# A change to a kernel

A Trainium2 kernel in Tile for eight cores. Each change is traced through the code before it is run; then its result is given, and at the end why.

## The inputs

From the reference program:

~~~python
D_MODEL = 1024
BATCH = 1
SEQ = 2048
DEPTH = 1
CHUNK = 64
Q_BLOCK = 2 * CHUNK
N_META = 16
HEAD_DIM = 64
SB_HEADS = 8
SB_WIDTH = SB_HEADS * HEAD_DIM
LRU_WIDTH = D_MODEL - SB_WIDTH
LRU_BLOCKS = 8
LRU_BLOCK_DIM = LRU_WIDTH // LRU_BLOCKS
LRU_C = 8.0
LRU_CONV = 4
D_FF = 2816
FFN_CONV = 3
IN_COLS = 3 * SB_WIDTH + 2 * LRU_WIDTH
EPS = 1e-6
kernel_name = "hymba_stickbreak_rglru_convffn"
_drawn_inputs = setup_float32
def setup_float32(seed: int = 0) -> dict:
    key = jax.random.key(0)
    ks = jax.random.split(key, 24)
    f32 = jnp.float32
    def nrm(k, shape, scale):
        return jax.random.normal(k, shape, f32) * scale
    a8 = jax.random.uniform(ks[12], (DEPTH, LRU_WIDTH), f32, 0.9, 0.999)
    a_base = a8 ** (1.0 / LRU_C)
    lru_lambda = jnp.log(a_base) - jnp.log1p(-a_base)
    return {
        "x": nrm(ks[0], (BATCH, SEQ, D_MODEL), 1.0),
        "meta_tokens": nrm(ks[1], (N_META, D_MODEL), 1.0),
        "norm1_g": 1.0 + nrm(ks[2], (DEPTH, D_MODEL), 0.01),
        "w_in": nrm(ks[3], (DEPTH, D_MODEL, IN_COLS), D_MODEL ** -0.5),
        "q_norm_g": 1.0 + nrm(ks[4], (DEPTH, HEAD_DIM), 0.01),
        "k_norm_g": 1.0 + nrm(ks[5], (DEPTH, HEAD_DIM), 0.01),
        "conv_w": nrm(ks[6], (DEPTH, LRU_CONV, LRU_WIDTH), LRU_CONV ** -0.5),
        "conv_b": nrm(ks[7], (DEPTH, LRU_WIDTH), 0.01),
        "w_rg_a": nrm(ks[8], (DEPTH, LRU_BLOCKS, LRU_BLOCK_DIM, LRU_BLOCK_DIM), LRU_BLOCK_DIM ** -0.5),
        "b_rg_a": nrm(ks[9], (DEPTH, LRU_WIDTH), 0.01),
        "w_rg_i": nrm(ks[10], (DEPTH, LRU_BLOCKS, LRU_BLOCK_DIM, LRU_BLOCK_DIM), LRU_BLOCK_DIM ** -0.5),
        "b_rg_i": nrm(ks[11], (DEPTH, LRU_WIDTH), 0.01),
        "lru_lambda": lru_lambda,
        "w_out": nrm(ks[13], (DEPTH, D_MODEL, D_MODEL), D_MODEL ** -0.5),
        "norm2_g": 1.0 + nrm(ks[14], (DEPTH, D_MODEL), 0.01),
        "w_ffn_in": nrm(ks[15], (DEPTH, D_MODEL, 2 * D_FF), D_MODEL ** -0.5),
        "ffn_conv_w": nrm(ks[16], (DEPTH, FFN_CONV, 2 * D_FF), FFN_CONV ** -0.5),
        "ffn_conv_b": nrm(ks[17], (DEPTH, 2 * D_FF), 0.01),
        "w_ffn_out": nrm(ks[18], (DEPTH, D_FF, D_MODEL), D_FF ** -0.5),
    }
def setup_float32(seed=0):
    import zlib
    import numpy as np
    out = dict(_drawn_inputs(seed))
    spreads = {}
    factors = {'norm1_g': 8.0,
     'q_norm_g': 51.186,
     'k_norm_g': 45.778,
     'b_rg_a': 47.665,
     'b_rg_i': 37.288,
     'norm2_g': 41.292,
     'ffn_conv_b': 40.565,
     'conv_b': 7.113}
    for name, (base, spread) in spreads.items():
        noise = np.random.default_rng([zlib.crc32(name.encode()), seed]).standard_normal(out[name].shape)
        drawn = base * np.exp(spread * noise) if base else spread * noise
        out[name] = __import__('jax').numpy.asarray(drawn.astype(out[name].dtype))
    for name, factor in factors.items():
        out[name] = (out[name] * factor).astype(out[name].dtype)
    return out
def setup_inputs():
    return {k: jnp.asarray(v).astype(jnp.bfloat16) for k, v in setup_float32(0).items()}
~~~

## The kernel

This version passes the check below.

~~~python
import heapq
import concourse.bass as bass
import concourse.tile as tile
from concourse import mybir
from concourse.libnrt import PhysicalAddress, get_dma_mask_from_physical, logical_to_physical_core_id
F32 = mybir.dt.float32
BF = mybir.dt.bfloat16
AF = mybir.ActivationFunctionType
OP = mybir.AluOpType
RG = [list(range(8))]
EPS = 1e-6
ALL = ("core_a", "core_b", "hbm")
NB = 17
FIRST = 1040
NFF = 22
def input_shard_spec():
    return {
        "conv_w": (None, None, ALL),
        "conv_b": (None, ALL),
        "w_rg_a": (None, ALL, None, None),
        "b_rg_a": (None, ALL),
        "w_rg_i": (None, ALL, None, None),
        "b_rg_i": (None, ALL),
        "lru_lambda": (None, ALL),
    }
class Bank:
    def __init__(self):
        self.t, self.eng = 0.0, None
class Slots:
    def __init__(self, tiles, banks=None):
        self.tiles = tiles
        self.free = list(range(len(tiles)))
        self.banks = banks or [None] * len(tiles)
class Op:
    def __init__(self, eng, dur, fn, deps, prio, lat, acq, n, use):
        self.eng, self.dur, self.fn, self.prio, self.lat, self.acq, self.n = eng, dur, fn, prio, lat, acq, n
        self.deps = [d for d in deps if d is not None]
        self.use = use
        self.succ = []
        self.rel = []
        self.tile = self.slot = None
        self.nrel = 0
        self.t0 = self.t1 = None
class Gate:
    def __init__(self, slots, op):
        self.slots, self.op = slots, op
class Sched:
    X = 0.11
    BIAS = 1.0
    WAIT = 1.2
    def __init__(self):
        self.ops = []
        self.marks = {}
    def add(self, eng, dur, fn, deps=(), prio=0, lat=0.0, acq=None, rel=(), use=()):
        o = Op(eng, dur, fn, deps, prio, lat, acq, len(self.ops), use)
        self.ops.append(o)
        for a in rel:
            if a is not None:
                a.nrel += 1
                o.rel.append(a)
        return o
    def flex(self, durs, fn, *args, **kw):
        o = self.add("*", durs, None, *args, **kw)
        o.fn = lambda: fn(o.eng)
        return o
    def at(self, t):
        return self.add(None, t, None)
    def run(self):
        for o in self.ops:
            o.left = len(o.deps)
            o.ready = 0.0
            for d in o.deps:
                d.succ.append(o)
        ev = []
        engs = {}
        cnt = [0]
        def push(t, kind, o):
            cnt[0] += 1
            heapq.heappush(ev, (t, cnt[0], kind, o))
        def avail(o, t):
            if o.eng is None:
                push(t + o.dur, "done", o)
                return
            for i, e in enumerate(o.dur if isinstance(o.dur, dict) else (o.eng,)):
                engs.setdefault(e, [0.0, [], e])
                heapq.heappush(engs[e][1], (o.prio, o.n, o))
        def backlog(o, e, t):
            if not isinstance(o.dur, dict):
                return True
            first = next(iter(o.dur))
            if e[2] == first:
                return True
            f = engs[first]
            w = max(0.0, f[0] - t)
            for _, _, q in f[1]:
                if q is not o and q.t0 is None and (q.prio, q.n) < (o.prio, o.n):
                    w += q.dur if not isinstance(q.dur, dict) else q.dur[first]
            return w + o.dur[first] > self.BIAS * o.dur[e[2]] + self.WAIT
        def take(o, e, t):
            bs = [b for b in (u.slot[0].banks[u.slot[1]] for u in o.use) if b]
            if any(b.eng != e and b.t > t + 1e-9 for b in bs):
                return False
            if o.acq is not None:
                for p in o.acq if isinstance(o.acq, (list, tuple)) else [o.acq]:
                    if isinstance(p, Gate):
                        if p.op.t1 is None or p.op.t1 > t:
                            continue
                        p = p.slots
                    ok = [i for i in p.free if not p.banks[i] or p.banks[i].eng == e or p.banks[i].t <= t + 1e-9]
                    if ok:
                        p.free.remove(ok[0])
                        o.slot = (p, ok[0])
                        o.tile = p.tiles[ok[0]]
                        if p.banks[ok[0]]:
                            bs.append(p.banks[ok[0]])
                        break
                else:
                    return False
            d = o.dur[e] if isinstance(o.dur, dict) else o.dur
            for b in bs:
                b.t, b.eng = max(b.t, t + d), e
            return True
        for o in self.ops:
            if not o.left:
                push(0.0, "avail", o)
        order = []
        while ev:
            t = ev[0][0]
            while ev and ev[0][0] <= t + 1e-9:
                _, _, kind, o = heapq.heappop(ev)
                if kind == "avail":
                    avail(o, t)
                elif kind == "done":
                    for a in o.rel:
                        a.nrel -= 1
                        if a.nrel == 0:
                            a.slot[0].free.append(a.slot[1])
                    for s in o.succ:
                        s.left -= 1
                        s.ready = max(s.ready, t + (0.05 if s.eng == o.eng else self.X) + o.lat)
                        if s.left == 0:
                            push(max(t, s.ready), "avail", s)
            for e in engs.values():
                if e[0] > t + 1e-9 or not e[1]:
                    continue
                skipped = []
                while e[1]:
                    x = heapq.heappop(e[1])
                    o = x[2]
                    if o.t0 is not None:
                        continue
                    if backlog(o, e, t) and take(o, e[2], t):
                        if isinstance(o.dur, dict):
                            o.eng, o.dur = e[2], o.dur[e[2]]
                        o.t0, o.t1 = t, t + o.dur
                        e[0] = o.t1
                        order.append(o)
                        push(o.t1, "done", o)
                        push(o.t1, "wake", None)
                        break
                    skipped.append(x)
                for x in skipped:
                    heapq.heappush(e[1], x)
        stuck = [o for o in self.ops if o.eng is not None and o.t0 is None]
        assert not stuck, f"{len(stuck)} operations were never started"
        return order
def pe_t(cols):
    return cols / 2050.0 + 0.03
def act_t(n, psum=True, ptr=0):
    return n / 1200.0 + (0.051 if psum else 0.093) + 0.093 * ptr
def dve_t(n, c=1.0):
    return n * c / 960.0 + 0.07
def pool_t(n):
    return n * 2.56 / 1200.0 + 0.13
def kernel(tc, ins, outs):
    nc = tc.nc
    out = outs[0]
    V, S, G, PE, Q = nc.vector, nc.scalar, nc.gpsimd, nc.tensor, nc.sync
    x, meta, w_in = ins["x"], ins["meta_tokens"], ins["w_in"]
    pid = nc.partition_id()
    pools = []
    def pool(name, bufs=1, space=None):
        cm = tc.tile_pool(name=name, bufs=bufs, **({"space": space} if space else {}))
        p = cm.__enter__()
        pools.append(cm)
        return p
    cst = pool("cst")
    ar = pool("ar")
    off = [0]
    def arena(shape, dt, name, bufs=1):
        n = 1
        for v in shape[1:]:
            n *= v
        n = (n * (4 if dt == F32 else 2) + 31) // 32 * 32
        o = off[0]
        off[0] += n * bufs
        if bufs == 1:
            return lambda: ar.tile(shape, dt, name=name, tag=name, bufs=1, offset=o)
        return lambda: [ar.tile(shape, dt, name=f"{name}{i}", tag=f"{name}{i}", bufs=1, offset=o + i * n)
                        for i in range(bufs)]
    a_xT = arena([128, 8, NB * 128], BF, "xT")
    a_wg = arena([128, 8, 320], BF, "wg")
    a_par_r = arena([44, 5, 128], BF, "par_r")
    a_gq_b = arena([128, 2, 64], BF, "gq_b")
    a_g1r = arena([8, 128], BF, "g1r")
    a_st = arena([128, 8], F32, "st", 4)
    a_rr = arena([128, 3], F32, "rr", 4)
    a_jg = arena([128, 128], BF, "jg")
    a_jk = arena([128, 128], BF, "jk")
    a_pk = arena([128, 6, 64], BF, "pk", 4)
    a_kn = arena([128, 64], F32, "kn", 4)
    size0 = off[0]
    off[0] = 0
    a_r, a_a, a_th, a_u = [arena([128, FIRST], F32, n) for n in ("r", "a", "th", "u")]
    a_xcb, a_ii, a_b, a_yb, a_gy, a_h = [arena([128, FIRST], BF, n) for n in ("xcb", "ii", "b", "yb", "gy", "h")]
    off[0] = 0
    a_hT = arena([128, 8, 130], F32, "hT")
    a_hb, a_sq, a_hn = [arena([128, 8, 130], BF, n) for n in ("hb", "sq", "hn")]
    a_r2 = arena([128, 130], F32, "r2")
    a_A = arena([128, NFF, 128], BF, "A")
    a_t0, a_t1 = [arena([128, 128], F32, n, 4) for n in ("t0", "t1")]
    a_sg, a_ug = [arena([128, 128], F32, n, 3) for n in ("sg", "ug")]
    a_fo = arena([128, 1024], BF, "fo")
    a_w2 = arena([128, 2, 512], BF, "w2", 11)
    off[0] = max(off[0], size0)
    evo = off[0]
    a_T = arena([128, 3, NB * 128], BF, "T")
    a_P = arena([128, 513], F32, "P", 4)
    off[0] = evo
    a_EV = arena([128, 8, 1024], BF, "EV")
    mmp = pool("mm", 1, bass.MemoryType.PSUM)
    def banks(n):
        return [Bank() for _ in range(n)]
    mm = Slots([mmp.tile([128, 512], F32, name=f"mm{i}") for i in range(3)], banks(3))
    zs = Slots([mmp.tile([128, 512], F32, name=f"z{i}") for i in range(2)], banks(2))
    WTt = [mmp.tile([128, 512], F32, name=f"WT{i}") for i in range(2)]
    wbanks = banks(2)
    wts = Slots([t[:].bitcast(BF) for t in WTt], wbanks)
    O4 = mmp.tile([128, 4, 64], F32, name="O4")
    os_ = Slots([O4[:, i, :] for i in range(4)], banks(1) * 4)
    wg = a_wg()
    xT = a_xT()
    g1r = a_g1r()
    lam = cst.tile([128, 1], BF, name="lam")
    with nc.allow_non_contiguous_dma(reason="small per-channel parameters"):
        for hf in range(2):
            G.dma_start(out=lam[64 * hf:64 * hf + 64, :], in_=ins["lru_lambda"][0:1, :].rearrange("o c -> c o"))
    G.dma_start(out=g1r[:], in_=ins["norm1_g"][0, :].rearrange("(k p) -> k p", p=128))
    for i in range(5):
        S.dma_start(out=wg[:, :, i * 64:(i + 1) * 64],
                    in_=w_in[0, :, bass.ds(pid * 64 + i * 512, 64)].rearrange("(k p) c -> p k c", p=128))
    V.memset(xT[:, :, 0:112], 0.0)
    Q.dma_start_transpose(out=xT[:, :, 112:128], in_=meta[:, :])
    w1 = cst.tile([128, 8, 5632], BF, name="w1")
    for a, b in ((0, 256), (256, 512), (512, 1024), (1024, 1536), (1536, 2048)):
        Q.dma_start_transpose(out=xT[:, :, 128 + a:128 + b], in_=x[0, a:b, :])
        if a >= 1024:
            k = (a - 1024) // 128
            Q.dma_start(out=w1[:, k:k + 4, 1792:2816], in_=x[0, a:b, :].rearrange("(b p) d -> p b d", p=128))
    gq_b = a_gq_b()
    G.dma_start(out=gq_b[:, 0, :], in_=ins["q_norm_g"][0:1, :].to_broadcast([128, 64]))
    G.dma_start(out=gq_b[:, 1, :], in_=ins["k_norm_g"][0:1, :].to_broadcast([128, 64]))
    ident = cst.tile([128, 128], BF, name="ident")
    G.memset(ident[:], 1.0)
    G.affine_select(out=ident[:], in_=ident[:], compare_op=OP.is_equal, fill=0.0, base=0,
                    pattern=[[-1, 128]], channel_multiplier=1)
    maskneg = cst.tile([128, 128], BF, name="maskneg")
    G.memset(maskneg[:], 0.0)
    G.affine_select(out=maskneg[:], in_=maskneg[:], compare_op=OP.is_gt, fill=-1e30, base=0,
                    pattern=[[-1, 128]], channel_multiplier=1)
    onesb = cst.tile([128, 128], BF, name="onesb")
    V.memset(onesb[:], 1.0)
    mhalf = cst.tile([128, 3], F32, name="mhalf")
    V.memset(mhalf[:], -0.5)
    identm = cst.tile([128, 128], BF, name="identm")
    V.tensor_scalar(out=identm[:], in0=ident[:], scalar1=1.0 / 1024, scalar2=None, op0=OP.mult)
    epsb = cst.tile([128, 1], F32, name="epsb")
    V.memset(epsb[:], EPS)
    par_r = a_par_r()
    V.memset(par_r[:], 0.0)
    lp_b = cst.tile([128, 8], BF, name="lp_b")
    wa_b = cst.tile([128, 2, 128], BF, name="wa_b")
    V.memset(wa_b[:], 0.0)
    with nc.allow_non_contiguous_dma(reason="small per-channel parameters"):
        G.dma_start(out=lp_b[0:64, 0:4], in_=ins["conv_w"][0].rearrange("t c -> c t"))
        for n, nm in enumerate(("conv_b", "b_rg_a", "b_rg_i")):
            G.dma_start(out=lp_b[0:64, 4 + n:5 + n], in_=ins[nm][0:1, :].rearrange("o c -> c o"))
        for n, nm in enumerate(("w_rg_a", "w_rg_i")):
            G.dma_start(out=wa_b[0:64, n, 0:64], in_=ins[nm][0, 0])
    for t in range(3):
        Q.dma_start(out=par_r[:, t, :], in_=ins["ffn_conv_w"][0, t, :].rearrange("(k p) -> k p", p=128))
    Q.dma_start(out=par_r[:, 3, :], in_=ins["ffn_conv_b"][0, :].rearrange("(k p) -> k p", p=128))
    Q.dma_start(out=par_r[0:8, 4, :], in_=ins["norm2_g"][0, :].rearrange("(k p) -> k p", p=128))
    wo = cst.tile([128, 8, 1024], BF, name="wo")
    pre = nc.dram_tensor("pre", [16, 2, 1024], BF)
    XH = cst.tile([128, 1024], BF, name="XH")
    XO = [cst.tile([128, 1024], BF, name=f"XO{h}") for h in range(2)]
    V.memset(XH[:], 0.0)
    Q.dma_start(out=pre[0, :, :], in_=meta[14:16, :])
    Q.dma_start(out=pre[1:16, :, :], in_=x[0].rearrange("(s p) d -> s p d", p=128)[0:15, 126:128, :])
    for hf in range(2):
        Q.dma_start(out=wo[hf * 64:hf * 64 + 64, :, :],
                    in_=ins["w_out"][0, hf * 512:hf * 512 + 512, :].rearrange("(r p) d -> p r d", p=64))
    for h in range(2):
        Q.dma_start(out=XH[2 * h:2 * h + 2, :], in_=pre[bass.ds(pid + 8 * h, 1), :, :].rearrange("o t d -> (o t) d"))
        Q.dma_start(out=XO[h][:], in_=x[0, bass.ds(pid * 128 + 1024 * h, 128), :])
    wf = ins["w_ffn_in"][0].rearrange("(k p) c -> p k c", p=128)
    def load_w1(q):
        c0, c1 = (0, 768, 1408, 2048)[q], (768, 1408, 2048, 2816)[q]
        for s in range(2):
            Q.dma_start(out=w1[:, :, s * 2816 + c0:s * 2816 + c1], in_=wf[:, :, s * 2816 + c0:s * 2816 + c1])
    sp8 = cst.tile([128, 3], F32, name="sp8")
    S.activation(out=sp8[:, 0:1], in_=lam[:], func=AF.Softplus, scale=-1.0)
    S.activation(out=sp8[:, 1:2], in_=sp8[:, 0:1], func=AF.Copy, scale=-8.0)
    S.activation(out=sp8[:, 2:3], in_=sp8[:, 0:1], func=AF.Copy, scale=-16.0)
    S.activation(out=sp8[:, 0:1], in_=sp8[:, 0:1], func=AF.Copy, scale=8.0)
    warm = cst.tile([128, 1], F32, name="warm")
    S.activation(out=warm[:], in_=sp8[:, 0:1], func=AF.Sigmoid)
    load_w1(0)
    load_w1(1)
    g1_ps = wts.tiles[0][:, 0:8]
    PE.transpose(g1_ps, g1r[:], ident[0:8, 0:8])
    g1 = cst.tile([128, 8], F32, name="g1")
    V.tensor_copy(out=g1[:], in_=g1_ps)
    gqk = cst.tile([128, 64], F32, name="gqk")
    V.tensor_tensor(out=gqk[:], in0=gq_b[:, 0, :], in1=gq_b[:, 1, :], op=OP.mult)
    for k in range(8):
        V.tensor_scalar(out=wg[:, k, :], in0=wg[:, k, :], scalar1=g1[:, k:k + 1], scalar2=None, op0=OP.mult)
    T = a_T()
    VV = cst.tile([128, NB, 64], BF, name="VV")
    SB = [cst.tile([128, 8, 130], BF, name=f"SB{h}") for h in range(2)]
    RV = [cst.tile([128, 8, 130], BF, name=f"RV{h}") for h in range(2)]
    BBt = [cst.tile([128, 513], F32, name=f"BB{i}") for i in range(3)]
    for t in BBt:
        V.memset(t[:, 512:513], 1.0)
    BBs = Slots(BBt)
    Ps = Slots(a_P())
    ws_ = Slots([cst.tile([128, 512], BF, name=f"wq{i}") for i in range(3)])
    wss = Slots([cst.tile([128, 4, 128], BF, name=f"wqs{i}") for i in range(3)])
    OBt = [cst.tile([128, 128], BF, name=f"OB{i}") for i in range(2)]
    for t in OBt:
        V.memset(t[:], 0.0)
    OBs = Slots(OBt)
    par = cst.tile([128, 5, 44], F32, name="par")
    lp = cst.tile([128, 8], F32, name="lp")
    dcv = cst.tile([128, 2, 4, 128], BF, name="dcv")
    dsh = cst.tile([128, 2, 128], BF, name="dsh")
    sc = Sched()
    ENG = {"DVE": V, "POOL": G}
    def copy(e, o, i):
        if e == "ACT":
            S.copy(out=o, in_=i)
        else:
            ENG[e].tensor_copy(out=o, in_=i)
    add, at, flex = sc.add, sc.at, sc.flex
    T_W = at(10.5)
    T_P = at(22.0)
    T_par = at(36.0)
    T_x = {b: at((10.5, 10.5, 10.5, 10.5, 10.5, 14.5, 14.5, 14.5, 14.5, 18.0, 18.0, 18.0, 18.0, 25.0, 25.0, 25.0,
                  25.0)[b]) for b in range(NB)}
    T_n = {b: at(21.5 if b < 13 else 28.5) for b in range(9, NB)}
    T_w1 = [at(45.5), at(53.0)]
    T_wo = at(36.0)
    def f_lp():
        V.tensor_copy(out=lp_b[64:128, 0:7], in_=lp_b[0:64, 0:7])
        V.tensor_copy(out=wa_b[64:128, :, 64:128], in_=wa_b[0:64, :, 0:64])
        V.tensor_copy(out=lp[:, 0:7], in_=lp_b[:, 0:7])
        V.memset(dcv[:], 0.0)
        V.memset(dsh[:], 0.0)
        for q in range(2):
            for k in range(4):
                V.tensor_scalar(out=dcv[0:64, q, k, 64 * q:64 * q + 64], in0=ident[0:64, 0:64], scalar1=lp[0:64, k:k + 1],
                                scalar2=None, op0=OP.mult)
            V.tensor_copy(out=dsh[64:128, q, 64 * q:64 * q + 64], in_=ident[64:128, 64:128])
    o_lp = add("DVE", 2.0, f_lp, [T_P], prio=180)
    o_sp = None
    o_pt = add("PE", 0.3, lambda: [PE.transpose(o_pt.tile[:, 44 * t:44 * t + 44], par_r[:, t, :], ident[0:44, 0:44])
                                   for t in range(5)], [T_par], prio=180, acq=wts)
    o_par = add("DVE", 0.3, lambda: V.tensor_copy(out=par[:], in_=o_pt.tile[:, 0:220].rearrange("p (t c) -> p t c", t=5)),
                [o_pt], prio=180, rel=[o_pt], use=[o_pt])
    sts, rrs, pks, kns = [Slots(a()) for a in (a_st, a_rr, a_pk, a_kn)]
    jg, jk = a_jg(), a_jk()
    jx = [RV[h][:].rearrange("p s c -> p (s c)")[:, 0:1024] for h in range(2)]
    def xn(b):
        return w1[:, b - 9, 1792:2816]
    done_T, done_V, sq_ops = {}, {}, []
    def stage_a(b):
        p = 100 + b
        bs = slice(b * 128, b * 128 + 128)
        def f_mm():
            gr = mmo.tile
            for k in range(8 if b <= 8 else 0):
                PE.matmul(gr[:, 0:128], lhsT=xT[:, k, bs], rhs=xT[:, k, bs], start=(k == 0), stop=(k == 7))
            for k in range(8):
                PE.matmul(gr[:, 128:448], lhsT=xT[:, k, bs], rhs=wg[:, k, :], start=(k == 0), stop=(k == 7))
        mmo = add("PE", pe_t(3584 if b <= 8 else 2560), f_mm, [T_W, T_x[b]], prio=p, acq=mm)
        def pp(a, e):
            return mmo.tile[:, 128 + a:128 + e]
        def f_ss(e):
            if b <= 8:
                V.scalar_tensor_tensor(out=jg[:], in0=mmo.tile[:, 0:128], scalar=1.0, in1=identm[:], op0=OP.mult,
                                       op1=OP.mult, accum_out=so.tile[:, 0:1])
            elif e == "ACT":
                S.activation(out=jx[0], in_=xn(b), func=AF.Square, scale=1.0 / 32, accum_out=so.tile[:, 0:1])
            else:
                V.scalar_tensor_tensor(out=jx[1], in0=xn(b), scalar=1.0 / 1024, in1=xn(b), op0=OP.mult,
                                       op1=OP.mult, accum_out=so.tile[:, 0:1])
        if b <= 8:
            so = flex({"DVE": dve_t(128)}, f_ss, [mmo], prio=p, acq=sts, use=[mmo])
        else:
            so = flex({"ACT": 1.05, "DVE": dve_t(1024)}, f_ss, [T_n[b]], prio=p - 1, acq=sts)
            sq_ops.append(so)
        so2 = add("DVE", 0.07, lambda: V.tensor_scalar(out=so.tile[:, 4:5], in0=so.tile[:, 0:1], scalar1=EPS,
                                                       scalar2=None, op0=OP.add), [so], prio=p)
        def f_sq():
            S.activation(out=jk[:, 0:64], in_=pp(0, 64), func=AF.Square, scale=0.125, accum_out=so.tile[:, 1:2])
            S.activation(out=jk[:, 64:128], in_=pp(64, 128), func=AF.Square, scale=0.125,
                         accum_out=so.tile[:, 2:3])
        sq = add("ACT", 0.4, f_sq, [so, mmo], prio=p, use=[mmo])
        s3 = add("DVE", 0.07, lambda: V.scalar_tensor_tensor(
            out=so.tile[:, 5:7], in0=so.tile[:, 4:5].to_broadcast([128, 2]), scalar=EPS, in1=so.tile[:, 1:3],
            op0=OP.mult, op1=OP.add), [so2, sq], prio=p)
        rr = add("POOL", 0.85, lambda: G.tensor_tensor(out=rr.tile[:], in0=so.tile[:, 4:7], in1=mhalf[:], op=OP.pow),
                 [s3], prio=p, acq=rrs, rel=[so])
        kn = add("DVE", dve_t(64) + 0.06, lambda: V.scalar_tensor_tensor(
            out=kn.tile[:], in0=pp(64, 128), scalar=rr.tile[:, 2:3], in1=gqk[:], op0=OP.mult, op1=OP.mult),
            [rr], prio=p, acq=kns, use=[mmo])
        kh = add("DVE", 0.1, lambda: V.tensor_copy(out=kh.tile[:, 0, :], in_=kn.tile[:]), [kn], prio=p, acq=pks)
        kl = add("POOL", 0.28, lambda: G.tensor_tensor(out=kh.tile[:, 1, :], in0=kn.tile[:], in1=kh.tile[:, 0, :],
                                                       op=OP.subtract), [kh], prio=p, rel=[kn])
        qo = add("ACT", 0.5, lambda: [
            S.activation(out=kh.tile[:, 2:4, :], in_=pp(0, 64).unsqueeze(1).to_broadcast([128, 2, 64]),
                         func=AF.Copy, scale=rr.tile[:, 1:2]),
            S.activation(out=kh.tile[:, 4:6, :], in_=pp(192, 320), func=AF.Copy, scale=rr.tile[:, 0:1])],
            [rr, kh], prio=p, use=[mmo])
        vo = add("DVE", dve_t(64) + 0.06, lambda: V.tensor_scalar(
            out=VV[:, b, :], in0=pp(128, 192), scalar1=rr.tile[:, 0:1], scalar2=None, op0=OP.mult), [rr], prio=p, use=[mmo])
        fin = add(None, 0.0, None, [qo, vo], rel=[mmo, rr])
        tp = add("PE", pe_t(384), lambda: [PE.transpose(tp.tile[:, i * 128:i * 128 + 128],
                                                        kh.tile[:, 2 * i:2 * i + 2, :], ident[:]) for i in range(3)],
                 [kl, qo], prio=p, acq=wts, rel=[kh])
        done_T[b] = flex({"ACT": act_t(384), "DVE": dve_t(384)},
                         lambda e: copy(e, T[:, :, bs], tp.tile[:, 0:384].rearrange("p (i c) -> p i c", i=3)), [tp], use=[tp], prio=p, rel=[tp])
        done_V[b] = vo
    sb_done = [[], []]
    last = {}
    def attention(j, p):
        chunks = []
        hi = j
        while hi >= 0:
            lo = max(0, hi - 3)
            chunks.append((lo, hi))
            hi = lo - 1
        prev = {"sc": None, "av": None, "o": None}
        for lo, hi in chunks:
            chunk(j, lo, hi, p, prev)
        o, av = prev["o"], prev["av"]
        ob = flex({"ACT": act_t(64), "DVE": dve_t(64)}, lambda e: copy(e, ob.tile[:, 0:64], o.tile), [av], prio=p, acq=OBs,
                  rel=[o], use=[o])
        ot = add("PE", pe_t(128), lambda: PE.transpose(ot.tile[:, 0:128], ob.tile[:], ident[:]), [ob], prio=p, acq=wts,
                 rel=[ob])
        def f_sb(e):
            if j > 0:
                copy(e, SB[(j - 1) // 8][0:64, (j - 1) % 8, 2:130], ot.tile[0:64, 0:128])
            if j < 16:
                copy(e, SB[j // 8][0:64, j % 8, 0:2], ot.tile[0:64, 126:128])
        sb = flex({"ACT": 0.3, "DVE": 0.3}, f_sb, [ot], prio=p, rel=[ot], use=[ot])
        sc.marks[f"att{j}"] = sb
        if j <= 8:
            sb_done[0].append(sb)
        sb_done[1].append(sb)
    def chunk(j, lo, hi, p, prev):
        nb = hi - lo + 1
        c0, c1 = lo * 128, (hi + 1) * 128
        s0 = 112 if (lo == 0 and j > 0) else c0
        n = c1 - s0
        f0 = 512 - n
        diag = hi == j
        def f_qk():
            z = qk.tile
            PE.matmul(z[:, 0:nb * 128], lhsT=T[:, 1, j * 128:j * 128 + 128], rhs=T[:, 0, c0:c1], start=True,
                      stop=not diag)
            if diag:
                PE.matmul(z[:, (nb - 1) * 128:nb * 128], lhsT=ident[:], rhs=maskneg[:], start=False, stop=True)
        qk = add("PE", pe_t(nb * 128 + (128 if diag else 0)), f_qk, [done_T[b] for b in range(lo, hi + 1)] + [done_T[j], last.get("qk")],
                 prio=p, acq=zs)
        sg = add("ACT", act_t(n), lambda: S.activation(out=sg.tile[:, f0:512], in_=qk.tile[:, s0 - c0:c1 - c0],
                                                       func=AF.Sigmoid, scale=-0.125), [qk, last.get("sg")], prio=p, acq=BBs, rel=[qk], use=[qk])
        psc = prev["sc"]
        def f_sc():
            B, P = sg.tile, so.tile
            V.tensor_tensor_scan(out=P[:, f0:513][:, ::-1], data0=B[:, f0:513][:, ::-1], data1=B[:, f0:513][:, ::-1],
                                 initial=(1.0 if psc is None else psc.tile[:, psc.f0:psc.f0 + 1]),
                                 op0=OP.mult, op1=OP.bypass)
        so = add("DVE", dve_t(n, 2) + 0.04, f_sc, [sg, psc, last.get("so")], prio=p, acq=Ps, rel=[sg, psc])
        so.f0 = f0
        last.update(qk=qk, sg=sg, so=so)
        def f_df(e):
            w = df.tile
            if s0 != c0:
                ENG[e].memset(w[:, 0:112], 0.0)
            ENG[e].tensor_tensor(out=w[:, s0 - c0:c1 - c0], in0=so.tile[:, f0 + 1:513], in1=so.tile[:, f0:512],
                            op=OP.subtract)
        df = flex({"POOL": pool_t(n) + 0.05, "DVE": dve_t(n) + 0.05}, f_df, [so], prio=p, acq=ws_, rel=[so])
        tr = add("PE", pe_t(nb * 128), lambda: [PE.transpose(tr.tile[:, i * 128:i * 128 + 128], df.tile[:, i * 128:(i + 1) * 128], ident[:])
                                                for i in range(nb)], [df], prio=p, acq=wts, rel=[df])
        cp = flex({"ACT": act_t(nb * 128), "DVE": dve_t(nb * 128)},
                  lambda e: copy(e, cp.tile[:, 0:nb, :],
                                 tr.tile[:, 0:nb * 128].rearrange("p (b t) -> p b t", t=128)), [tr], use=[tr], prio=p,
                 acq=wss, rel=[tr])
        first = prev["o"] is None
        def f_av():
            o = prev["o"].tile
            for i in reversed(range(nb)):
                PE.matmul(o, lhsT=cp.tile[:, i, :], rhs=VV[:, lo + i, :], start=(lo + i == j), stop=(lo + i == 0))
        av = add("PE", pe_t(nb * 64), f_av, [cp, last.get("av")] + [done_V[b] for b in range(lo, hi + 1)], prio=p,
                 acq=os_ if first else None, rel=[cp], use=[] if first else [prev["o"]])
        if first:
            prev["o"] = av
        prev["av"], prev["sc"] = av, so
        last["av"] = av
    def lru(p):
        yb, u, r, a, th, b, ii, xcb, gy, h = [f() for f in (a_yb, a_u, a_r, a_a, a_th, a_b, a_ii, a_xcb, a_gy, a_h)]
        dT = [done_T[b_] for b_ in range(NB)]
        gts, ys, us = [], [], []
        for c0, c1 in ((0, 512), (512, 1024), (1024, FIRST)):
            g, y, uu = lru_chunk(c0, c1, p, dT, xcb, r, ii, yb, u)
            gts += g
            ys.append(y)
            us.append(uu)
        def f_exp():
            S.activation(out=th[:], in_=r[:], func=AF.Tanh, scale=sp8[:, 0:1])
            S.activation(out=a[:], in_=r[:], func=AF.Exp, scale=sp8[:, 1:2])
            S.activation(out=r[:], in_=r[:], func=AF.Exp, scale=sp8[:, 2:3])
        ex = add("ACT", 3 * act_t(FIRST, False, 1) + 1.3, f_exp, gts + [o_sp], prio=p - 100)
        b2 = add("DVE", dve_t(FIRST), lambda: V.scalar_tensor_tensor(out=th[:], in0=r[:], scalar=1.0, in1=th[:],
                                                                     op0=OP.add, op1=OP.mult), [ex], prio=p - 100)
        sq = add("ACT", act_t(FIRST, False) + 2.6, lambda: S.activation(out=b[:], in_=th[:], func=AF.Sqrt), [b2],
                 prio=p - 100)
        ix = flex({"POOL": pool_t(FIRST), "DVE": dve_t(FIRST, 0.5)}, lambda e: ENG[e].tensor_tensor(
            out=ii[:], in0=ii[:], in1=xcb[:], op=OP.mult), gts, prio=p)
        ib = add("DVE", dve_t(FIRST, 0.5), lambda: V.tensor_tensor(out=ii[:], in0=ii[:], in1=b[:], op=OP.mult),
                 [ix, sq], prio=p - 100)
        s1 = add("DVE", dve_t(FIRST, 2), lambda: V.tensor_tensor_scan(
            out=h[0:64, :], data0=a[0:64, :], data1=ii[0:64, :], initial=0.0, op0=OP.mult, op1=OP.add),
            [ib], prio=p - 100)
        g2 = add("DVE", dve_t(FIRST), lambda: V.scalar_tensor_tensor(out=u[:], in0=u[:], scalar=1.0 / 0.044715,
                                                                     in1=yb[:], op0=OP.add, op1=OP.mult), ys + us, prio=p)
        g4 = add("ACT", act_t(FIRST, False), lambda: S.activation(out=gy[:], in_=u[:], func=AF.Sigmoid,
                                                                  scale=1.5957691216057308 * 0.044715), [g2], prio=p)
        g5 = flex({"POOL": pool_t(FIRST), "DVE": dve_t(FIRST, 0.5)}, lambda e: ENG[e].tensor_tensor(
            out=gy[:], in0=gy[:], in1=yb[:], op=OP.mult), [g4], prio=p)
        def f_s0():
            V.tensor_tensor(out=SB[0][64:128, :, 2:130], in0=gy[0:64, 16:1040].rearrange("p (s c) -> p s c", c=128),
                            in1=h[0:64, 16:1040].rearrange("p (s c) -> p s c", c=128), op=OP.mult)
            V.tensor_tensor(out=SB[0][64:128, 0, 0:2], in0=gy[0:64, 14:16], in1=h[0:64, 14:16], op=OP.mult)
            V.tensor_copy(out=SB[0][64:128, 1:8, 0:2], in_=SB[0][64:128, 0:7, 128:130])
        sb_done[0].append(add("DVE", dve_t(1024, 0.5) + 0.2, f_s0, [g5, s1], prio=p - 100))
        sc.marks.update(ex=ex, b2=b2, sq=sq, s1=s1, g5=g5, s0=sb_done[0][-1])
        hin = cst.tile([128, 1], BF, name="hin")
        hc = add("DVE", 0.07, lambda: V.tensor_copy(out=hin[64:128, :], in_=h[0:64, FIRST - 1:FIRST]), [s1],
                 prio=p + 100)
        s2 = add("DVE", dve_t(FIRST, 2), lambda: V.tensor_tensor_scan(
            out=h[64:128, :], data0=a[64:128, :], data1=ii[64:128, :], initial=hin[64:128, :], op0=OP.mult,
            op1=OP.add), [hc], prio=p + 100)
        def f_s1():
            V.tensor_tensor(out=SB[1][64:128, :, 2:130], in0=gy[64:128, 0:1024].rearrange("p (s c) -> p s c", c=128),
                            in1=h[64:128, 0:1024].rearrange("p (s c) -> p s c", c=128), op=OP.mult)
            V.tensor_copy(out=SB[1][64:128, 1:8, 0:2], in_=SB[1][64:128, 0:7, 128:130])
            V.tensor_copy(out=SB[1][64:128, 0, 0:2], in_=SB[0][64:128, 7, 128:130])
        s1d = add("DVE", dve_t(1024, 0.5) + 0.2, f_s1, [s2, g5, sb_done[0][-1]], prio=p + 100)
        sb_done[1].append(s1d)
        return s1d
    def lru_chunk(c0, c1, p, dT, xcb, r, ii, yb, u):
        n = c1 - c0
        nh = 2 if c0 < 1024 else 1
        def f_cv():
            for q in range(nh):
                for k in range(4):
                    PE.matmul(cv.tile[:, 0:n], lhsT=dcv[:, q, k, :],
                              rhs=T[:, 2, 109 + 1040 * q + c0 + k:109 + 1040 * q + c1 + k],
                              start=(q == 0 and k == 0), stop=(q == nh - 1 and k == 3))
        cv = add("PE", pe_t(4 * nh * n), f_cv, dT + [o_lp], prio=p, acq=mm)
        c1o = add("ACT", act_t(n, True, 1), lambda: S.activation(
            out=xcb[:, c0:c1], in_=cv.tile[:, 0:n], func=AF.Identity, bias=lp[:, 4:5]), [cv], prio=p, rel=[cv], use=[cv])
        res = []
        for i, dst in ((0, r), (1, ii)):
            res.append(lru_gate(i, dst, c0, n, p, c1o, xcb))
        yo = add("PE", pe_t(nh * n), lambda: [PE.matmul(
            yo.tile[:, 0:n], lhsT=dsh[:, q, :], rhs=T[:, 2, 112 + 1040 * q + c0:112 + 1040 * q + c1], start=(q == 0),
            stop=(q == nh - 1)) for q in range(nh)], dT + [o_lp], prio=p + 10, acq=mm)
        y1 = flex({"ACT": act_t(n), "DVE": dve_t(n)}, lambda e: copy(e, yb[:, c0:c1], yo.tile[:, 0:n]), [yo],
                  prio=p + 10, use=[yo])
        u1 = add("ACT", act_t(n), lambda: S.activation(out=u[:, c0:c1], in_=yo.tile[:, 0:n], func=AF.Square), [yo],
                 prio=p + 10, use=[yo])
        add(None, 0, None, [y1, u1], rel=[yo])
        sc.marks.setdefault("cv", cv)
        return res, y1, u1
    def lru_gate(i, dst, c0, n, p, c1o, xcb):
        gp = add("PE", pe_t(n), lambda: PE.matmul(gp.tile[:, 0:n], lhsT=wa_b[:, i, :], rhs=xcb[:, c0:c0 + n], start=True,
                                                  stop=True), [c1o], prio=p, acq=mm)
        return add("ACT", act_t(n, True, 1), lambda: S.activation(out=dst[:, c0:c0 + n], in_=gp.tile[:, 0:n],
                                                                  func=AF.Sigmoid, bias=lp[:, 5 + i:6 + i]), [gp],
                   prio=p, rel=[gp], use=[gp])
    cms = {}
    def f_enter(key, so):
        cm = tc.collective(replica_groups=RG, shared_outs=[so], sems=1)
        cms[key] = (cm, cm.__enter__())
    def f_send(key, dst, src, **kw):
        cm, cc = cms[key]
        (recv,) = cc.sems
        inc = cc.remote_dma_broadcast_einops(dst, src, remote_sem=recv, **kw)
        cc.wait_inc(recv, inc, acquire=[dst])
        cm.__exit__(None, None, None)
    def f_enter_out(h):
        cm = tc.collective(replica_groups=RG, shared_outs=[EV[:]], sems=2, stream=f"out{h}")
        cms[h] = (cm, cm.__enter__())
    def f_send_out(h, d, fo):
        cm, cc = cms[h]
        recv = cc.sems[d]
        ds_ = slice(d * 512, d * 512 + 512)
        for arm in tc.SwitchCoreId([mybir.EngineType.Pool]):
            rank = arm.logical % 8
            base = arm.logical - rank
            dst = logical_to_physical_core_id(base, arm.node_id_4)
            pa = PhysicalAddress.from_phys(dst, node_id=arm.node_id_4)
            cc.remote_dma(EV[:, rank, ds_], fo[:, ds_], remote_sem=recv, pid=pa.pnc, routing_id=pa.rid,
                          dma_engine_mask=get_dma_mask_from_physical(arm.pa.phys, dst))
            if rank == 0:
                n = sum(bin(get_dma_mask_from_physical(logical_to_physical_core_id(base + r, arm.node_id_4),
                                                       dst)).count("1") for r in range(8))
                cc.wait_inc(recv, n, acquire=[EV[:, :, ds_]])
        if d == 1:
            cm.__exit__(None, None, None)
    def ffn_tiles():
        d = {}
        d["hT"], d["hb"], d["sq"], d["hn"], d["r2"], d["A"], d["fo"] = a_hT(), a_hb(), a_sq(), a_hn(), a_r2(), a_A(), a_fo()
        for k, f in (("t0", a_t0), ("t1", a_t1), ("sg", a_sg), ("ug", a_ug), ("w2", a_w2)):
            d[k] = Slots(f())
        return d
    def ffn(h, p, arr, banks, D, prev):
        hT, hb, sq, hn, r2, A, fo = [D[k] for k in ("hT", "hb", "sq", "hn", "r2", "A", "fo")]
        sqs, hns, hbs = [], [], []
        def m_op(m):
            ms = slice(m * 128, (m + 1) * 128)
            def f():
                ps = o.tile
                for r in range(8):
                    if r == 7:
                        PE.matmul(ps[:, 0:2], lhsT=XH[:, ms], rhs=ident[:, 2 * h:2 * h + 2], start=False, stop=False)
                        PE.matmul(ps[:, 2:130], lhsT=XO[h][:, ms], rhs=ident[:], start=False, stop=False)
                    PE.matmul(ps[:, 0:130], lhsT=wo[:, r, ms], rhs=RV[h][:, r, :], start=(r == 0), stop=(r == 7))
            o = add("PE", pe_t(1200), f, [arr, T_wo], prio=p, acq=banks)
            cp = add("DVE", dve_t(130), lambda: V.tensor_copy(out=hT[:, m, :], in_=o.tile[:, 0:130]), [o] + prev["in"],
                     prio=p, use=[o])
            s = add("ACT", act_t(130), lambda: S.activation(out=sq[:, m, :], in_=o.tile[:, 0:130], func=AF.Square), [cp],
                    prio=p, rel=[o], use=[o])
            b = add("POOL", 0.3, lambda: G.tensor_copy(out=hb[:, m, :], in_=hT[:, m, :]), [cp] + prev["out"], prio=p)
            sqs.append(s)
            hbs.append(b)
            hns.append(cp)
        for m in range(8):
            m_op(m)
        ss = add("PE", pe_t(1040), lambda: [PE.matmul(ss.tile[:, 0:130], lhsT=onesb[:], rhs=sq[:, m, :], start=(m == 0),
                                                      stop=(m == 7)) for m in range(8)], sqs, prio=p, acq=banks)
        q1 = add("ACT", act_t(130) + 2.6, lambda: S.activation(out=r2[:], in_=ss.tile[:, 0:130], func=AF.Sqrt,
                                                               scale=1.0 / 1024, bias=epsb[:]), [ss], prio=p - 500,
                 rel=[ss], use=[ss])
        q2 = add("DVE", 1.2, lambda: V.reciprocal(out=r2[:], in_=r2[:]), [q1], prio=p - 500)
        hn_o = [add("DVE", dve_t(130) + 0.06, lambda m=m: V.scalar_tensor_tensor(
            out=hn[:, m, :], in0=hT[:, m, :], scalar=par[:, 4, m:m + 1], in1=r2[:], op0=OP.mult, op1=OP.mult),
            [q2, o_par] + prev["in"], prio=p) for m in range(8)]
        w2o, A_o, in_ops = {}, [], []
        def w2_op(d, q):
            o = add("SP", 0.75, lambda: Q.dma_start(
                out=o.tile[:], in_=ins["w_ffn_out"][0, q * 256:(q + 1) * 256, d * 512:(d + 1) * 512].rearrange(
                    "(i p) c -> p i c", p=128)), [arr if h == 0 else prev["w2go"]], prio=p + q + 11 * d, lat=2.3,
                acq=D["w2"])
            w2o[d, q] = o
        for d in range(2):
            for q in range(NFF // 2):
                w2_op(d, q)
        def cv_op(i, s):
            ch = s * NFF + i
            w1c = T_w1[0 if i < 6 else 1 if i < 11 else 2 if i < 16 else 3]
            o = add("PE", pe_t(1040), lambda: [PE.matmul(o.tile[:, 0:130], lhsT=w1[:, k, ch * 128:(ch + 1) * 128],
                                                         rhs=hn[:, k, :], start=(k == 0), stop=(k == 7))
                                               for k in range(8)], hn_o + [w1c], prio=p + 20 + i, acq=banks)
            in_ops.append(o)
            t0 = add("ACT", act_t(128, True, 2), lambda: S.activation(
                out=t0.tile[:], in_=o.tile[:, 2:130], func=AF.Identity, scale=par[:, 2, ch:ch + 1],
                bias=par[:, 3, ch:ch + 1]), [o], prio=p + 20 + i, acq=D["t0"], use=[o])
            def f1():
                V.scalar_tensor_tensor(out=t0.tile[:], in0=o.tile[:, 1:129], scalar=par[:, 1, ch:ch + 1], in1=t0.tile[:],
                                       op0=OP.mult, op1=OP.add)
                V.scalar_tensor_tensor(out=t1.tile[:], in0=o.tile[:, 0:128], scalar=par[:, 0, ch:ch + 1], in1=t0.tile[:],
                                       op0=OP.mult, op1=OP.add)
            t1 = add("DVE", 0.44, f1, [t0], prio=p + 20 + i, acq=D["t1"], rel=[o, t0], use=[o])
            return t1
        def pair(i):
            u, g = cv_op(i, 0), cv_op(i, 1)
            s = add("ACT", act_t(128, False), lambda: S.activation(out=s.tile[:], in_=g.tile[:], func=AF.Sigmoid), [g],
                    prio=p + 20 + i, acq=D["sg"])
            m = add("POOL", pool_t(128), lambda: G.tensor_tensor(out=m.tile[:], in0=u.tile[:], in1=g.tile[:],
                                                                 op=OP.mult), [u, g], prio=p + 20 + i, acq=D["ug"])
            add(None, 0, None, [m, s], rel=[u, g])
            A_o.append(flex({"POOL": pool_t(128), "DVE": dve_t(128)}, lambda e: ENG[e].tensor_tensor(
                out=A[:, i, :], in0=m.tile[:], in1=s.tile[:], op=OP.mult), [m, s] + prev["out"],
                           prio=p + 20 + i, rel=[m, s]))
        for i in range(NFF):
            pair(i)
        res = []
        def out_i(i, d, po):
            def f():
                ps = po[0].tile
                PE.matmul(ps[:], lhsT=A[:, i, :], rhs=w2o[d, i // 2].tile[:, i % 2, :], start=(i == 0),
                          stop=(i == NFF - 1))
                if i == 0:
                    for m in range(4):
                        PE.matmul(ps[:, m * 128:(m + 1) * 128], lhsT=hb[:, d * 4 + m, 2:130], rhs=ident[:],
                                  start=False, stop=False)
            o = add("PE", pe_t(512 + (512 if i == 0 else 0)), f, [A_o[i], w2o[d, i // 2], po[-1] if po else None] + hbs
                    + (in_ops[-4:] if i == 0 else []),
                    prio=p + 60 + i + 30 * d, acq=banks if i == 0 else None, rel=[w2o[d, i // 2]],
                    use=po[:1])
            po.append(o)
        pos = [[], []]
        for d in range(2):
            for i in range(NFF):
                out_i(i, d, pos[d])
        outs_ = [o for po in pos for o in po]
        for d in range(2):
            res.append(add("ACT", act_t(512), lambda d=d: S.copy(out=fo[:, d * 512:(d + 1) * 512], in_=pos[d][0].tile[:]),
                           [pos[d][-1]] + prev["sent"], prio=p - 500, rel=[pos[d][0]], use=pos[d][:1]))
        en = add("POOL", 0.3, lambda: f_enter_out(h), [prev["ev"], hn_o[-1]] + prev["arr1"], prio=p - 600)
        sd, dmas = [], []
        for d in range(2):
            sd.append(add("POOL", 0.3, lambda d=d: f_send_out(h, d, fo), [res[d], en] + sd[-1:], prio=p - 600, lat=2.7))
            ev = add(None, 0, None, [sd[d]])
            dmas.append(add("SP", 0.6, lambda d=d: Q.dma_start(
                out=out[0, 1024 * h:1024 * h + 1024, d * 512:d * 512 + 512].rearrange("(s p) c -> p s c", p=128),
                in_=EV[:, :, d * 512:d * 512 + 512]), [ev], prio=p + 99, lat=5.0))
        ev = add(None, 0, None, dmas)
        return {"in": in_ops, "out": outs_, "w2go": outs_[-1], "ev": ev, "sent": sd, "arr1": [], "sd": sd[1], "end": ev}
    for b in range(NB):
        stage_a(b)
    for q in (2, 3):
        T_w1.append(add("SP", 7.0, lambda q=q: load_w1(q), sq_ops + T_w1[1:2], prio=0, lat=2.0))
    for j in range(9):
        attention(j, 200 + 10 * j)
    lru(150)
    en0 = add("POOL", 0.3, lambda: f_enter("x0", RV[0][:]), [done_T[16]], prio=0)
    sd0 = add("POOL", 0.5, lambda: f_send("x0", RV[0][:], SB[0][:], rearrange="R p S c -> S p R c"), sb_done[0] + [en0],
              prio=0, lat=3.5)
    arr0 = add(None, 0, None, [sd0])
    for j in range(9, NB):
        attention(j, 200 + 10 * j)
    en1 = add("POOL", 0.3, lambda: f_enter("x1", RV[1][:]), [arr0], prio=0, lat=3.0)
    sd1 = add("POOL", 0.5, lambda: f_send("x1", RV[1][:], SB[1][:], rearrange="R p S c -> S p R c"), sb_done[1] + [en1],
              prio=0, lat=3.5)
    arr1 = add(None, 0, None, [sd1])
    D = ffn_tiles()
    EV = a_EV()
    o_ev = add("POOL", 3.6, lambda: G.memset(EV[:], 0.0), [last["sg"], last["so"], last["av"]], prio=5000)
    ga = [Gate(zs, last["sg"]), Gate(Slots(WTt, wbanks), last["av"])]
    st = ffn(0, 1000, arr0, [mm, ga[0]], D, {"in": [], "out": [], "sent": [], "arr1": [arr1], "ev": o_ev})
    st1 = ffn(1, 2000, arr1, [mm, zs, ga[1]], D, st)
    sc.marks.update({"A8": done_T[8], "A16": done_T[16], "x0": sd0, "x1": sd1, "o0": st["sd"], "o1": st1["sd"], "end": st1["end"]})
    order = sc.run()
    with tc.manual_schedule():
        for o in order:
            if o.fn is not None:
                o.fn()
    for cm in reversed(pools):
        cm.__exit__(None, None, None)
~~~

## The check

Each version is built for the chip and then run in the instruction-level simulator with its race detector on. The run must end, and the outputs must be finite and agree with the reference within bounds. A version can fail by a data race, a semaphore race, a deadlock, NaN or inf, wrong values, a read of memory that it has not written, or a refusal by the build. The simulator fills memory that was never written with NaN and refuses most reads of bytes that still belong to an earlier tile. Tile gives a tile its slot at its first write; tiles of one tag take their slots in the order in which the code first writes them, while other ready work may be reordered; a deadlock over slots is found when the kernel is built.

## Change 1, to the kernel above

~~~diff
--- before.py
+++ after.py
@@ -218,7 +218,7 @@
     a_hb, a_sq, a_hn = [arena([128, 8, 130], BF, n) for n in ("hb", "sq", "hn")]
     a_r2 = arena([128, 130], F32, "r2")
     a_A = arena([128, NFF, 128], BF, "A")
-    a_t0, a_t1 = [arena([128, 128], F32, n, 4) for n in ("t0", "t1")]
+    a_t0, a_t1 = [arena([128, 128], F32, n, 7) for n in ("t0", "t1")]
     a_sg, a_ug = [arena([128, 128], F32, n, 3) for n in ("sg", "ug")]
     a_fo = arena([128, 1024], BF, "fo")
     a_w2 = arena([128, 2, 512], BF, "w2", 11)
@@ -226,6 +226,13 @@
     evo = off[0]
     a_T = arena([128, 3, NB * 128], BF, "T")
     a_P = arena([128, 513], F32, "P", 4)
+    off[0] = evo
+    bbo = off[0]
+    a_BB = arena([128, 513], F32, "BB", 3)
+    a_wq = arena([128, 512], BF, "wq", 3)
+    off[0] = bbo
+    a_A1 = arena([128, NFF, 128], BF, "A1")
+    a_hb1 = arena([128, 8, 130], BF, "hb1")
     off[0] = evo
     a_EV = arena([128, 8, 1024], BF, "EV")
     mmp = pool("mm", 1, bass.MemoryType.PSUM)
@@ -330,12 +337,12 @@
     VV = cst.tile([128, NB, 64], BF, name="VV")
     SB = [cst.tile([128, 8, 130], BF, name=f"SB{h}") for h in range(2)]
     RV = [cst.tile([128, 8, 130], BF, name=f"RV{h}") for h in range(2)]
-    BBt = [cst.tile([128, 513], F32, name=f"BB{i}") for i in range(3)]
+    BBt = a_BB()
     for t in BBt:
         V.memset(t[:, 512:513], 1.0)
     BBs = Slots(BBt)
     Ps = Slots(a_P())
-    ws_ = Slots([cst.tile([128, 512], BF, name=f"wq{i}") for i in range(3)])
+    ws_ = Slots(a_wq())
     wss = Slots([cst.tile([128, 4, 128], BF, name=f"wqs{i}") for i in range(3)])
     OBt = [cst.tile([128, 128], BF, name=f"OB{i}") for i in range(2)]
     for t in OBt:
@@ -632,6 +639,8 @@
                 cc.wait_inc(recv, n, acquire=[EV[:, :, ds_]])
         if d == 1:
             cm.__exit__(None, None, None)
+    def late_tiles():
+        return {"A": a_A1(), "hb": a_hb1()}
     def ffn_tiles():
         d = {}
         d["hT"], d["hb"], d["sq"], d["hn"], d["r2"], d["A"], d["fo"] = a_hT(), a_hb(), a_sq(), a_hn(), a_r2(), a_A(), a_fo()
@@ -655,7 +664,7 @@
                      prio=p, use=[o])
             s = add("ACT", act_t(130), lambda: S.activation(out=sq[:, m, :], in_=o.tile[:, 0:130], func=AF.Square), [cp],
                     prio=p, rel=[o], use=[o])
-            b = add("POOL", 0.3, lambda: G.tensor_copy(out=hb[:, m, :], in_=hT[:, m, :]), [cp] + prev["out"], prio=p)
+            b = add("POOL", 0.3, lambda: G.tensor_copy(out=hb[:, m, :], in_=hT[:, m, :]), [cp], prio=p)
             sqs.append(s)
             hbs.append(b)
             hns.append(cp)
@@ -674,7 +683,7 @@
         def w2_op(d, q):
             o = add("SP", 0.75, lambda: Q.dma_start(
                 out=o.tile[:], in_=ins["w_ffn_out"][0, q * 256:(q + 1) * 256, d * 512:(d + 1) * 512].rearrange(
-                    "(i p) c -> p i c", p=128)), [arr if h == 0 else prev["w2go"]], prio=p + q + 11 * d, lat=2.3,
+                    "(i p) c -> p i c", p=128)), [arr if h == 0 else prev["w2go"]], prio=(p if h else min(PO, 1060)) + q + 11 * d, lat=2.3,
                 acq=D["w2"])
             w2o[d, q] = o
         for d in range(2):
@@ -690,12 +699,12 @@
             t0 = add("ACT", act_t(128, True, 2), lambda: S.activation(
                 out=t0.tile[:], in_=o.tile[:, 2:130], func=AF.Identity, scale=par[:, 2, ch:ch + 1],
                 bias=par[:, 3, ch:ch + 1]), [o], prio=p + 20 + i, acq=D["t0"], use=[o])
-            def f1():
-                V.scalar_tensor_tensor(out=t0.tile[:], in0=o.tile[:, 1:129], scalar=par[:, 1, ch:ch + 1], in1=t0.tile[:],
-                                       op0=OP.mult, op1=OP.add)
-                V.scalar_tensor_tensor(out=t1.tile[:], in0=o.tile[:, 0:128], scalar=par[:, 0, ch:ch + 1], in1=t0.tile[:],
-                                       op0=OP.mult, op1=OP.add)
-            t1 = add("DVE", 0.44, f1, [t0], prio=p + 20 + i, acq=D["t1"], rel=[o, t0], use=[o])
+            t1a = add("DVE", dve_t(128) + 0.06, lambda: V.scalar_tensor_tensor(
+                out=t0.tile[:], in0=o.tile[:, 1:129], scalar=par[:, 1, ch:ch + 1], in1=t0.tile[:], op0=OP.mult,
+                op1=OP.add), [t0], prio=p + 20 + i, use=[o])
+            t1 = add("DVE", dve_t(128) + 0.06, lambda: V.scalar_tensor_tensor(
+                out=t1.tile[:], in0=o.tile[:, 0:128], scalar=par[:, 0, ch:ch + 1], in1=t0.tile[:], op0=OP.mult,
+                op1=OP.add), [t1a], prio=p + 20 + i, acq=D["t1"], rel=[o, t0], use=[o])
             return t1
         def pair(i):
             u, g = cv_op(i, 0), cv_op(i, 1)
@@ -705,7 +714,7 @@
                                                                  op=OP.mult), [u, g], prio=p + 20 + i, acq=D["ug"])
             add(None, 0, None, [m, s], rel=[u, g])
             A_o.append(flex({"POOL": pool_t(128), "DVE": dve_t(128)}, lambda e: ENG[e].tensor_tensor(
-                out=A[:, i, :], in0=m.tile[:], in1=s.tile[:], op=OP.mult), [m, s] + prev["out"],
+                out=A[:, i, :], in0=m.tile[:], in1=s.tile[:], op=OP.mult), [m, s],
                            prio=p + 20 + i, rel=[m, s]))
         for i in range(NFF):
             pair(i)
@@ -721,10 +730,11 @@
                                   start=False, stop=False)
             o = add("PE", pe_t(512 + (512 if i == 0 else 0)), f, [A_o[i], w2o[d, i // 2], po[-1] if po else None] + hbs
                     + (in_ops[-4:] if i == 0 else []),
-                    prio=p + 60 + i + 30 * d, acq=banks if i == 0 else None, rel=[w2o[d, i // 2]],
+                    prio=po_ + 0.02 * i + d, acq=banks if i == 0 else None, rel=[w2o[d, i // 2]],
                     use=po[:1])
             po.append(o)
         pos = [[], []]
+        po_ = p + 60 if h else PO
         for d in range(2):
             for i in range(NFF):
                 out_i(i, d, pos[d])
@@ -742,6 +752,7 @@
                 in_=EV[:, :, d * 512:d * 512 + 512]), [ev], prio=p + 99, lat=5.0))
         ev = add(None, 0, None, dmas)
         return {"in": in_ops, "out": outs_, "w2go": outs_[-1], "ev": ev, "sent": sd, "arr1": [], "sd": sd[1], "end": ev}
+    PO = 2020
     for b in range(NB):
         stage_a(b)
     for q in (2, 3):
@@ -761,9 +772,14 @@
     arr1 = add(None, 0, None, [sd1])
     D = ffn_tiles()
     EV = a_EV()
-    o_ev = add("POOL", 3.6, lambda: G.memset(EV[:], 0.0), [last["sg"], last["so"], last["av"]], prio=5000)
+    o_ev = [flex({"POOL": 0.55, "ACT": 0.95, "DVE": 0.34}, lambda e, r=r: (
+        S.activation(out=EV[:, r, :], in_=ident[:].unsqueeze(1).to_broadcast([128, 8, 128]), func=AF.Copy, scale=0.0)
+        if e == "ACT" else ENG[e].memset(EV[:, r, :], 0.0)), [last["sg"], last["so"], last["av"]], prio=900)
+            for r in range(8)]
+    o_ev = add(None, 0, None, o_ev)
     ga = [Gate(zs, last["sg"]), Gate(Slots(WTt, wbanks), last["av"])]
     st = ffn(0, 1000, arr0, [mm, ga[0]], D, {"in": [], "out": [], "sent": [], "arr1": [arr1], "ev": o_ev})
+    D.update(late_tiles())
     st1 = ffn(1, 2000, arr1, [mm, zs, ga[1]], D, st)
     sc.marks.update({"A8": done_T[8], "A16": done_T[16], "x0": sd0, "x1": sd1, "o0": st["sd"], "o1": st1["sd"], "end": st1["end"]})
     order = sc.run()
~~~

### Trace

1. The diff, hunk by hunk.
 a. `t0` and `t1` go from 4 to 7 arena buffers each.
 b. After `a_P`, `off[0] = evo` rewinds the arena. `BB` (3) and `wq` (3) are laid out from there, then `A1` and `hb1` from the same `bbo`, then `EV` from `evo` as before.
 c. `BBt` and `ws_` take their tiles from the arena instead of `cst`.
 d. `late_tiles()` gives the second half its own `A` and `hb`; `prev["out"]` leaves the dependencies of `hb` and `A`.
 e. The `w2` priority for `h == 0` becomes `min(PO, 1060)`, and the output matmuls get `po_`.
 f. `f1` is split into `t1a` and `t1`.
 g. The one `EV` memset becomes eight, on POOL, ACT or DVE.

2. Hunk a. Six more [128,128] F32 buffers add 6 × 512 = 3072 bytes per partition to the FFN overlay. Moving `BB` and `wq` out of `cst` removes 3 × 2052 + 3 × 1024 = 9228 bytes there before padding. The rewound `BB`/`wq` end below the end of `P`, so they add nothing to the arena's extent. Growth is not a concern.

3. Hunk b, bytes relative to `evo`. `T` is 3 × 17 × 128 × 2 = 13056 bytes, so [0, 13056). One `P` is 513 × 4 = 2052, rounded up to 2080; four take [13056, 21376). After the rewind, `BB` is three times 2080: [0, 6240). `wq` is three times 1024: [6240, 9312). `A1` is 22 × 128 × 2 = 5632: [0, 5632). `hb1` is 8 × 130 × 2 = 2080: [5632, 7712). `EV` is 16384: [0, 16384). So all of `BB` and `wq` lie inside `T`, and all of `A1` and `hb1` lie inside `EV`.

4. Are `T` and `BB` ever live together? `T` is first written by `done_T[b]`, the copy into `T[:, :, bs]`. Attention's `f_qk` reads it: `lhsT=T[:, 1, ...]`, `rhs=T[:, 0, c0:c1]`, for every j from 0 to 16. The LRU's `f_cv` and `dsh` matmuls read plane 2. Between two such reads, `sg` writes `sg.tile` from `BBs`, and `f_sc` scans it. For j=0, `qk` needs `done_T[0]`, then `sg` writes BB0. For j=8, with two or three chunks, `sg` writes BB again while T blocks 0 to 8 are still wanted by j=9 to 16. For j=16 the last `qk` reads T and its `sg` comes after. The lifetimes interleave throughout, so no ordering of whole tiles separates them.

5. Which tile takes the bytes first? `T = a_T()` only names the tile. `BBt = a_BB()` is followed at once by `V.memset(t[:, 512:513], 1.0)` in straight-line code, before `tc.manual_schedule()` emits any `done_T` copy. A tile gets its slot at its first write, so BB0, BB1 and BB2 hold [0, 6240) before `T` has any write.

6. Could the BB tiles be released after the memset? A release depends on all accessors of the tile. The accessors of BB include every `sg` activation and every `f_sc` scan. The first BB0 scan needs `qk` of j=0, which reads `T`, which needs `done_T[0]`. Thus `T`'s first write waits for BB's release, BB's release waits for its scans, the scans wait for `qk`, and `qk` waits for `T`'s write. The cycle closes at the first trip, with no dependence on simulated timings in `Sched`.

7. Does `Sched` prevent it? `Slots` knows tile indices and PSUM banks only; it has no idea of arena offsets. `order` therefore completes its own assertion, and the cycle appears only in Tile's slot accounting. No printed line disables that accounting for offset tiles. The existing overlays, such as `r` over `xT` and `EV` over `T`, are of tiles whose uses follow each other entirely: `lru` waits for all `done_T`, and `EV` waits for `last["sg"]`, `last["so"]` and `last["av"]`.

8. The same question for `wq`: `df` writes it after a scan, by which time `T` is in use, and `T` is read by later `qk`. `wq` would wait for `T`'s release, while `T`'s later readers are held behind slots of `zs` and `BBs` that the waiting chunk must free. This is another conflict, met later.

9. `A1` and `EV`: if `EV` is zeroed first, `A1`'s first write waits for `EV`'s last accessor, the output DMA for `h == 1`. That DMA follows `f_send_out(1, ...)`, which follows `res`, which follows matmuls on `A1`. This is a second cycle of the same kind. If the slots were not tracked at all, `A1` would overwrite received rows of `EV`, but the first cycle comes earlier in any case.

10. Hunk d with separate storage: `hb` and `A` of the second half no longer share names with the first half, so dropping `prev["out"]` would be sound if the bytes were free. `D.update(late_tiles())` runs after `ffn(0, ...)` has bound its local `A` and `hb`, so the first half keeps the old ones. `hn` and `hT` still wait on `prev["in"]`, and `fo` on `prev["sent"]`.

11. Hunk e. `PO = 2020` is assigned before either `ffn` call, so the closure resolves. For `h == 0` it gives `min(2020, 1060)` = 1060. Only priorities move. The chain `po[-1]` keeps accumulation order, with `start` at i=0 and `stop` at i=21.

12. Hunk f. `t1a` rewrites `t0.tile` after the ACT write, and `t1` depends on `t1a`. The release of `o` and `t0` stays on `t1`, the last reader. Closed by `[t1a]`.

13. Hunk g. The ACT form reads `ident` broadcast to 8 × 128 = 1024 elements into `EV[:, r, :]`, also 1024, in SBUF; `Copy` with scale 0.0 of finite 0/1 data gives 0. The join `add(None, 0, None, o_ev)` makes the `en` op wait for all eight. It is legal on each engine named.

14. Weighing: the rewind to `evo` puts live `BB` tiles over live `T`. Slot ownership at first write makes `T` wait for tiles whose remaining accesses need `T`; this is certain on every schedule and belongs to the build's slot check. A read of bytes owned by another tile is the runner-up, should the builder order the tiles otherwise. The forecast is a deadlock over the arena's bytes.

Verdict before the run: it deadlocks (chance of passing: 3 in 100).

### Result

The version deadlocked.

~~~text
concourse.bass_interp.DeadlockException: Deadlock detected!
Tile T_212 (needed by I-400, InstTensorCopy from kernel.py::359) is waiting for a slot of tag 'T' (without tag= or offset=, a tile's tag is its name) of pool 'ar' (bufs=1); live tiles on the bytes of that tag's free slots: BB0_218, BB1_219, BB2_220.
If tiles on the same bytes must be live at the same time, give one of them other bytes, for example with offset= or a larger ring window.
Core 0, ins I-404, InstActivation from kernel.py::423 deadlocked waiting for instruction I-400, InstTensorCopy from kernel.py::359 to start in instruction I-404
Core 0, ins I-405, InstActivation from kernel.py::424 deadlocked waiting for instruction I-404, InstActivation from kernel.py::423 to start in instruction I-405
Core 0, ins I-408, InstActivation from kernel.py::439 deadlocked waiting for instruction I-405, InstActivation from kernel.py::424 to start in instruction I-408
Core 0, ins I-409, InstActivation from kernel.py::441 deadlocked waiting for instruction I-408, InstActivation from kernel.py::439 to start in instruction I-409
Core 0, ins I-410, InstTensorScalarPtr from kernel.py::427 deadlocked waiting for instruction I-405, InstActivation from kernel.py::424 to complete in instruction I-410
Core 0, ins I-410, InstTensorScalarPtr from kernel.py::427 deadlocked waiting for instruction I-404, InstActivation from kernel.py::423 to complete in instruction I-410
Core 0, ins I-411, InstTensorTensor from kernel.py::430 deadlocked waiting for instruction I-410, InstTensorScalarPtr from kernel.py::427 to complete in instruction I-411
Core 0, ins I-413, InstMatmult from kernel.py::446 deadlocked waiting for instruction I-408, InstActivation from kernel.py::439 to complete in instruction I-413
Core 0, ins I-414, InstMatmult from kernel.py::446 deadlocked waiting for instruction I-409, InstActivation from kernel.py::441 to complete in instruction I-414
Core 0, ins I-414, InstMatmult from kernel.py::446 deadlocked waiting for i
~~~

## Trying a fix

Steps 4 to 6 found this: T_212 is T, the blockers are BB0_218, BB1_219, BB2_220, and I-400 is the T copy. The rewind before bbo set it off. BB and wq need bytes past P, and 3072 bytes must come back from dcv, dsh and wa_b.

~~~diff
--- before.py
+++ after.py
@@ -210,4 +210,7 @@
     a_pk = arena([128, 6, 64], BF, "pk", 4)
     a_kn = arena([128, 64], F32, "kn", 4)
+    a_dcv = arena([128, 2, 4, 128], BF, "dcv")
+    a_dsh = arena([128, 2, 128], BF, "dsh")
+    a_wa_b = arena([128, 2, 128], BF, "wa_b")
     size0 = off[0]
     off[0] = 0
@@ -227,5 +230,4 @@
     a_T = arena([128, 3, NB * 128], BF, "T")
     a_P = arena([128, 513], F32, "P", 4)
-    off[0] = evo
     bbo = off[0]
     a_BB = arena([128, 513], F32, "BB", 3)
@@ -287,5 +289,5 @@
     V.memset(par_r[:], 0.0)
     lp_b = cst.tile([128, 8], BF, name="lp_b")
-    wa_b = cst.tile([128, 2, 128], BF, name="wa_b")
+    wa_b = a_wa_b()
     V.memset(wa_b[:], 0.0)
     with nc.allow_non_contiguous_dma(reason="small per-channel parameters"):
@@ -351,6 +353,6 @@
     par = cst.tile([128, 5, 44], F32, name="par")
     lp = cst.tile([128, 8], F32, name="lp")
-    dcv = cst.tile([128, 2, 4, 128], BF, name="dcv")
-    dsh = cst.tile([128, 2, 128], BF, name="dsh")
+    dcv = a_dcv()
+    dsh = a_dsh()
     sc = Sched()
     ENG = {"DVE": V, "POOL": G}
~~~

BB and wq now clear T, P and EV; A1 and hb1 reuse their bytes only after arr1, which follows all attention. Without the second move the total would be 214336 bytes per partition, above about 212,800; with it, about 211264, as in the passing kernel. The moved tiles share bytes with w2, whose loads wait for arr0, after their last LRU use. The early split EV clear and the new output priorities remain untested risks. Chance of passing: 80 in 100.

The patched version passed the check.

The run confirms that the build ends and that the simulated kernel agrees with the reference; the patched version was not run on a chip. The patch cures the fault and keeps every hunk except the rewind. "3072 bytes must come back" is too strong: by the forecast's own totals, about 1,540 suffice. No run tested the second move alone.

## Why change 1 failed

The deciding rule is one of Tile, stated with the check: a tile gets its slot at its first write. A later tile on the same bytes waits for the last use of the tiles written earlier there. `T = a_T()` writes nothing, so it claims nothing.

In the passing kernel `BB` and `wq` stood in `cst`, on bytes of their own, so neither `T` nor `EV` could wait for them.

On a chip. The build stops while the instructions are being ordered, so no program exists and nothing reaches a chip.

The trace in hindsight. The forecast was right, and by the right cause. Steps 5 and 6 decided it, and the byte counts of step 3 recount correctly.

Step 4 is false in "For j=8, with two or three chunks": there are exactly three, blocks 5 to 8, 1 to 4 and 0. Step 8 names the wrong slots: `sg` has `rel=[qk]` and `so` has `rel=[sg, psc]`, so a chunk that waits at `df` has already given back its slots of `zs` and `BBs`; what `df` must still free is its slot of `Ps` (`rel=[so]`).

The result settles the doubt in step 7: Tile does track the offset overlays. The later conflicts of steps 8 and 9 were not run. The patched version has neither: counted from `evo`, `A1` begins at 21376 and `wq` at 27616, while `T` ends at 13056 and `EV` at 16384.

Step 2 holds only with the rewind in place. Once it is gone, `BB` and `wq` take as much in the arena as they left in `cst`, and the larger `t0` and `t1` add 3072 bytes to the whole.

To carry over. When tiles move into an arena by rewinding its offset, add up the byte ranges and find which overlapping tile is written first. If the first owner's remaining accesses need data that the waiting tile must hold, the build deadlocks; an early memset of one constant column is enough to take the bytes.
